# A change to a kernel

A Trainium2 kernel in raw Bass. Each change is traced through the code before it is run; then its result is given, and at the end why.

## The inputs

From the reference program:

~~~python
D_MODEL = 1024
BATCH = 1
SEQ = 512
DEPTH = 2
N_EVEN = (DEPTH + 1) // 2
N_ODD = DEPTH // 2
RMS_EPS = 1e-6
ROPE_THETA = 10000.0
Q_BLOCK = 128
GRID_W = 64
D_FF = 2816
A_HEADS = 4
A_DH = 64
A_QK = A_HEADS * 2 * A_DH
A_V = A_HEADS * 2 * A_DH
B_HEADS = 8
B_DH = 64
B_W = B_HEADS * B_DH
NA_ROWS = 8
NA_COLS = 16
C_WIDTH = 512
C_BLOCKS = 8
C_BW = C_WIDTH // C_BLOCKS
CONV_W = 4
RG_C = 8.0
D_HEADS = 8
D_NOPE = 64
D_ROPE = 32
D_VDIM = 64
D_Q_RANK = 256
D_KV_RANK = 128
EVEN_IN = 2 * A_QK + A_V + 3 * B_W
EVEN_MIX = A_V + B_W
ODD_IN = 2 * C_WIDTH + D_Q_RANK + D_KV_RANK + D_ROPE
ODD_MIX = C_WIDTH + D_HEADS * D_VDIM
kernel_name = "hybrid_diff_na_rglru_mla_encoder"
~~~

The reference program's inputs, by name, type and shape:

~~~text
x: float32 [1, 512, 1024]
ffn1_norm: float32 [2, 1024]
ffn1_wg: float32 [2, 1024, 2816]
ffn1_wu: float32 [2, 1024, 2816]
ffn1_wd: float32 [2, 2816, 1024]
mix_norm: float32 [2, 1024]
ffn2_norm: float32 [2, 1024]
ffn2_wg: float32 [2, 1024, 2816]
ffn2_wu: float32 [2, 1024, 2816]
ffn2_wd: float32 [2, 2816, 1024]
final_norm: float32 [1024]
ev_w_in: float32 [1, 1024, 3072]
ev_w_out: float32 [1, 1024, 1024]
diff_lam: float32 [1, 4, 64]
diff_subln: float32 [1, 128]
na_rpb: float32 [1, 8, 15, 31]
od_w_in: float32 [1, 1024, 1440]
od_w_out: float32 [1, 1024, 1024]
conv_w: float32 [1, 4, 512]
conv_b: float32 [1, 512]
rg_wa: float32 [1, 2, 8, 64, 64]
rg_ba: float32 [1, 2, 512]
rg_wx: float32 [1, 2, 8, 64, 64]
rg_bx: float32 [1, 2, 512]
rg_lam: float32 [1, 2, 512]
mla_gq: float32 [1, 256]
mla_gkv: float32 [1, 128]
mla_wuq: float32 [1, 256, 768]
mla_wukv: float32 [1, 128, 1024]
~~~

## The kernel

This version passes the check below. Parts that the changes do not touch are left out, as marked.

~~~python
from contextlib import ExitStack
import numpy as np
import concourse.bass as bass
from concourse import mybir
ACT = mybir.ActivationFunctionType
ALU = mybir.AluOpType
AX = mybir.AxisListType.X
F32 = mybir.dt.float32
F32R = mybir.dt.float32r
P = 128
SEQ, D, FF = 512, 1024, 2816
KD = D // P
TT = SEQ // P
NF = FF // P
PAIRS = NF // 2
UNIT = 2048
EPS = 1e-6
GRID_R, GRID_C = 8, 64
WIN = 32
WSTART = (0, 8, 24, 32)
# ... lines 21 to 26 left out
U_EVEN = FFN_UNITS
U_ODD = U_FFN[2] + FFN_UNITS
N_UNITS = 4 * FFN_UNITS + EVEN_UNITS + ODD_UNITS
NS = 3
RP = PAIRS - NS
HALF = SEQ // 2
# ... lines 33 to 35 left out
STEPS = ((0, A11, B11), (0, A12, B21), (0, S2, S2), (0, S3, S3), (0, S1, S1), (0, S4, B22), (1, A11, B11),
         (0, A22, S4), (1, S2, S2), (1, A12, B21), (1, S1, S1), (1, S3, S3), (1, S4, B22), (1, A22, S4))
N_STEP = len(STEPS)
def build_trunk(nc, xT, units, gains, consts, colvec, lamvec, rpb, ident_d, perm_d, rope_a, rope_d, masks_d, out):
    ctx = ExitStack()
    with ctx:
        def sem(name):
            return ctx.enter_context(nc.semaphore(name))
        def sb(name, shape, dt=F32, stack=ctx):
            return stack.enter_context(nc.sbuf_tensor(name, shape, dt))
        x = sb("x", [P, KD, SEQ])
        xg_mem = ExitStack()
        xgh = sb("xgh", [P, KD, SEQ], F32R, xg_mem)
        xgl = sb("xgl", [P, KD, SEQ], F32R, xg_mem)
# ... lines 50 to 54 left out
        rB = sb("rB", [P, SEQ])
# ... lines 56 to 59 left out
        ident = sb("ident", [P, P])
# ... lines 61 to 78 left out
        even_mem = ExitStack()
        oA = sb("oA", [P, 4, SEQ], F32, even_mem)
# ... lines 81 to 93 left out
        aTh = sb("aTh", [P, 2, TT, 2 * P], F32R, aT_mem)
        aTl = sb("aTl", [P, 2, TT, 2 * P], F32R, aT_mem)
        aT_mem.close()
# ... lines 97 to 102 left out
        diff_mem.close()
        qbh = sb("qbh", [P, 4, SEQ], F32R, even_mem)
        qbl = sb("qbl", [P, 4, SEQ], F32R, even_mem)
        kbh = sb("kbh", [P, 4, SEQ], F32R, even_mem)
        kbl = sb("kbl", [P, 4, SEQ], F32R, even_mem)
# ... lines 108 to 119 stand in the diff
        ra = sb("ra", [P, 8, SEQ], F32, odd_mem)
        gc = sb("gc", [P, 4, SEQ], F32, odd_mem)
        rg_mem = ExitStack()
        u_mem = ExitStack()
        uh = sb("uh", [P, 4, SEQ], F32R, u_mem)
        ul = sb("ul", [P, 4, SEQ], F32R, u_mem)
        u_mem.close()
# ... lines 127 to 130 left out
        rg_mem.close()
# ... lines 132 to 163 left out
        ps = ctx.enter_context(nc.psum_tensor("ps", [P, 8, 512], F32))
        C_EPS, C_NLAM, C_KR = 0, 1, 2
        C_RN = 4
        C_NMX, C_SUM, C_REC, C_CF = 12, 16, 20, 24
# ... lines 168 to 170 left out
        recs = small[:, 80:88]
        V_CW, V_CB, V_BA, V_BX, V_LAM, V_GQ, V_GKV, V_SUB = 0, 16, 20, 28, 36, 44, 46, 47
        def col(c, n=1):
            return small[:, c:c + n]
# ... lines 175 to 185 left out
        w_half = sem("w_half")
# ... lines 187 to 213 left out
        def split_hi(act, c, p=0, n=UNIT):
            act.wait_ge(raw_in[c % 2], 16 * p + 16 * (c // 2 + 1))
            if c >= 2:
                act.wait_ge(w_half, 4 * p + 2 * (c - 1))
            nc.scalar.activation(wh[:, c % 2, 0:n], raw[:, c % 2, 0:n], ACT.Copy).then_inc(w_hi, 1)
        def split_lo(dve, c, p=0, n=UNIT):
            dve.wait_ge(w_hi, 2 * p + c + 1)
            nc.vector.tensor_tensor(wl[:, c % 2, 0:n], raw[:, c % 2, 0:n], wh[:, c % 2, 0:n].bitcast(F32),
                                    ALU.subtract).then_inc(w_lo, 1)
        def quarter(q):
            return slice(q * UNIT // 4, (q + 1) * UNIT // 4)
        def split_hi_part(act, c, q, nth):
# ... lines 226 to 228 left out
            ins = nc.scalar.activation(wh[:, c % 2, quarter(q)], raw[:, c % 2, quarter(q)], ACT.Copy)
            ins.then_inc(w_hi if q == 3 else w_hi_part, 1)
        def split_lo_part(pool, c, q, nth):
# ... lines 232 to 236 left out
            ins = nc.gpsimd.tensor_tensor(wl[:, c % 2, quarter(q)], raw[:, c % 2, quarter(q)],
# ... lines 238 to 242 left out
        def three(dst, lh, ll, rh, rl, first, last, onto=False):
            nc.tensor.matmul(dst, lh, rh, start=first, stop=False, skip_group_check=onto)
            nc.tensor.matmul(dst, lh, rl, start=False, stop=False, skip_group_check=onto)
            return nc.tensor.matmul(dst, ll, rh, start=False, stop=last, skip_group_check=onto)
        def block_T(pe, dst, c, m, width=P, step=256, nt=KD, m_step=P):
            s = c % 2
            for k in range(nt):
                o = k * step + m * m_step
                mm = three(dst, wh[:, s, o:o + width], wl[:, s, o:o + width],
                           xgh[:, k, :], xgl[:, k, :], k == 0, k == nt - 1)
            return mm
# ... lines 254 to 266 left out
        def finish_dve(dve, n, scale, last_unit, held=KD, split=None):
# ... lines 268 to 697 left out
        arms_done = sem("arms_done")
        rsa_done = sem("rsa_done")
        oan_done = sem("oan_done")
        mix_hi = sem("mix_hi")
        mix_lo = sem("mix_lo")
        mask_in = sem("mask_in")
        qb32_done = sem("qb32_done")
        qb_hi = sem("qb_hi")
        qb_lo = sem("qb_lo")
        vt_done = sem("vt_done")
        vb_hi = sem("vb_hi")
        vb_lo = sem("vb_lo")
# ... lines 710 to 760 left out
        STEP_SEMS = ("scores", "max", "exp", "rec", "turned", "hi", "lo", "pv")
        SN = {n: sem("n_" + n) for n in STEP_SEMS + ("scores_read", "o_hi", "o_lo")}
        SM = {n: sem("m_" + n) for n in STEP_SEMS + ("o",)}
        n_norm = sem("n_norm")
        n_norm2 = sem("n_norm2")
# ... lines 766 to 806 left out
        BE = U_EVEN
# ... lines 808 to 821 left out
        def diff_scores_pe(pe, i):
# ... lines 823 to 825 left out
            for m in range(2):
                r = slice(64 * m, 64 * m + 64)
                three(ps[:, b + m, :], qah[r, a, t * P:(t + 1) * P], qal[r, a, t * P:(t + 1) * P],
                      kah[r, a, :], kal[r, a, :], True, True).then_inc(sa_done, 1)
        def diff_max_dve(dve, i):
            b = 2 * (i % 2)
            dve.wait_ge(sa_done, 2 * i + 2)
            nc.vector.tensor_reduce(col(C_NMX + b, 2), ps[:, b:b + 2, :], AX, ALU.max,
                                    negate=True).then_inc(mxa_done, 1)
        def diff_exp_act(act, i):
            act.wait_ge(mxa_done, i + 1)
            if i >= 2:
                act.wait_ge(ta_done, i - 1)
            for m in range(2):
# ... lines 840 to 853 stand in the diff
                    diff_scores_pe(pe, i)
                j = i - 2
                if 0 <= j < 16:
# ... lines 857 to 861 left out
                    for k in range(TT):
                        mm = nc.tensor.transpose(ps[:, 4 + j % 2, k * P:(k + 1) * P],
                                                 eA[:, j % 2, 0, k * P:(k + 1) * P], ident[:, :])
# ... lines 865 to 878 left out
        def diff_act(act):
            for i in range(21):
                j = i - 2
                if 0 <= j < 16:
# ... lines 883 to 885 left out
                    nc.scalar.activation(aT_of(aTh, j), bank_of(j), ACT.Copy).then_inc(ah_done, 1)
                u = (i - 4) // 2
                if i % 2 and 0 <= u < 8:
                    act.wait_ge(pa_done, u + 1)
                    nc.scalar.activation(oA[:, u // 2, 2 * P * (u % 2):2 * P * (u % 2 + 1)],
                                         ps[:, 6 + u % 2, 0:2 * P], ACT.Copy).then_inc(oa_done, 1)
# ... lines 892 to 912 left out
        def diff_dve(dve):
            for i in range(20):
# ... lines 915 to 920 left out
                if 0 <= j < 16:
                    dve.wait_ge(ah_done, j + 1)
                    nc.vector.tensor_tensor(aT_of(aTl, j), bank_of(j), aT_of(aTh, j).bitcast(F32),
                                            ALU.subtract).then_inc(al_done, 1)
# ... lines 925 to 932 left out
        def diff_norm_act(act, a0):
            for a in (a0, a0 + 1):
                act.wait_ge(oa_done, 2 * a + 2)
                if a >= 2:
                    act.wait_ge(oan_done, a - 1)
                nc.scalar.activation(sqt[:, a % 2, :], oA[:, a, :], ACT.Square).then_inc(ssa_done, 1)
        def diff_sqrt_act(act, a0):
            for a in (a0, a0 + 1):
                act.wait_ge(asum_done, a + 1)
                nc.scalar.activation(sqt[:, a % 2, :], ps[:, 4 + a, :], ACT.Sqrt, bias=col(C_EPS),
                                     scale=1.0 / P).then_inc(arms_done, 1)
        def diff_norm_dve(dve, a):
            dve.wait_ge(arms_done, a + 1)
            nc.vector.reciprocal(sqt[:, a % 2, :], sqt[:, a % 2, :]).then_inc(rsa_done, 1)
            dve.wait_ge(rsa_done, a + 1)
            nc.vector.scalar_tensor_tensor(oA[:, a, :], oA[:, a, :], vec(V_SUB), sqt[:, a % 2, :],
                                           ALU.mult, ALU.mult).then_inc(oan_done, 1)
        def na_step(i):
            tp, h = i // 8, i % 8
            return tp, h, h // 2, slice(64 * (h % 2), 64 * (h % 2) + 64)
        def na_tile(i, t):
            tp = i // 8
            inner = t != tp
            return inner, (slice(0, 3) if inner else slice(0, 2) if tp == 0 else slice(1, 3))
        def na_probs(i, t):
# ... lines 958 to 964 stand in the diff
                pe.wait_ge(SN["scores_read"], i - 1)
            for t in range(2):
                w, q0 = WSTART[2 * tp + t], (2 * tp + t) * P
                keys = [k[rows, hp, :].rearrange("p (r c) -> p r c", r=GRID_R)[:, :, w:w + WIN]
# ... lines 969 to 1010 stand in the diff
            b, k = z // 4, z % 4
            c = BE + 12 + b // 4
            s = c % 2
            if k == 0:
# ... lines 1015 to 1020 stand in the diff
            mm = three(ps[:, 7, :], wh[:, s, o:o + P], wl[:, s, o:o + P], xgh[:, k, :], xgl[:, k, :], k == 0, k == 3)
            if k == 3:
                mm.then_inc(*((w_half, 2) if b % 4 == 3 else (wo_done, 1)))
        def wo_first_dve(dve, b):
            if b % 4 == 3:
                dve.wait_ge(w_half, 2 * (BE + 12 + b // 4 + 1))
            else:
                dve.wait_ge(wo_done, b - b // 4 + 1)
            nc.vector.tensor_tensor(x[:, b, :], ps[:, 7, :], x[:, b, :], ALU.add).then_inc(wo_read, 1)
        def wo_second_pe(pe):
            for b in range(KD):
                c = BE + 14 + b // 4
                s = c % 2
                pe.wait_ge(w_lo, c + 1)
                if b == 0:
                    pe.wait_ge(SN["lo"], 32)
                if b == 7:
                    pe.wait_ge(wo_read, 8)
                for k in range(4):
                    if b == 0:
                        pe.wait_ge(SN["o_lo"], (10, 12, 14, 16)[k])
                    o = k * 512 + (b % 4) * P
                    mm = three(ps[:, b, :], wh[:, s, o:o + P], wl[:, s, o:o + P],
                               xgh[:, 4 + k, :], xgl[:, 4 + k, :], k == 0, k == 3)
                    if b == 4 and k == 0:
# ... lines 1046 to 1052 stand in the diff
                act.wait_ge(pn_zero, 1)
            for t in range(2):
# ... lines 1055 to 1091 stand in the diff
            b = 2 * (i % 2)
            dve.wait_ge(bm_done, 2 if tp == 0 else 3 + h)
            dve.wait_ge(SN["scores"], 2 * i + 2)
# ... lines 1095 to 1148 stand in the diff
            n = heads.stop - heads.start
            rel = relb[:, heads, ::-1, w0:(w0 - WIN if w0 >= WIN else None):-1]
            mk = mask[:, kind:kind + 1, :].broadcast_to([P, 8 * n, WIN])
            nc.gpsimd.tensor_tensor(bm[:, slot, heads, :, :], rel, mk.rearrange("p (h j) c -> p h j c", h=n),
                                    ALU.add).then_inc(bm_done, 1)
        def na_pool(pool):
            pool.wait_ge(mask_in, 65 * 16)
            pool.wait_ge(al_done, 16)
            pool.wait_ge(oa_done, 8)
            nc.gpsimd.memset(pN[:, :, 0:3 * P], 0.0).then_inc(pn_zero, 1)
# ... lines 1159 to 1169 stand in the diff
                    pool.wait_ge(SN["scores_read"], j + 1)
                    bm_pool(pool, 0, 2, slice(j, j + 1))
        def mla_step(i):
            h, q0 = i // 2, 2 * P * (i % 2)
            return h, h // 2, slice(64 * (h % 2), 64 * (h % 2) + 64), q0
        def mla_bank(i):
            return 4 if i % 2 else 6
        def mla_scores_pe(pe, i, half):
            h, hp, rows, q0 = mla_step(i)
            b, v = h // 4, h % 4 // 2
            turned = slice(64, P) if h % 2 == 0 else slice(0, 64)
            nope = [(qb[rows, hp, q0:q0 + 2 * P], kb[rows, hp, :])
                    for qb, kb in ((qnh, knh), (qnh, knl), (qnl, knh))]
            rope = [(qb[turned, b, q0:q0 + 2 * P], kb[turned, v, :])
                    for qb, kb in ((qrh, krh), (qrh, krl), (qrl, krh))]
            if half == 0:
                pe.wait_ge(qn_lo, hp + 1)
                pe.wait_ge(kn_lo, hp + 1)
                pe.wait_ge(r_lo, 3 + b)
                if i >= 2:
                    pe.wait_ge(SM["exp"], 2 * (i - 1))
# ... lines 1191 to 1196 left out
            for s in range(3):
                for t in range(2):
# ... lines 1199 to 1203 left out
                    if i == 0 and half == 0 and s == 0 and t == 0:
                        mm.then_inc(w_half, 2)
        def mla_pe(pe):
            for i in range(19):
# ... lines 1208 to 1227 left out
                if 0 <= j < 16:
                    _, hp, _, _ = mla_step(j)
# ... lines 1230 to 1247 left out
        def mla_act(act):
            for i in range(20):
                j = i - 4
                if j >= 0:
                    _, hp, rows, q0 = mla_step(j)
# ... lines 1253 to 1277 left out
        def mla_max_dve(dve, i):
            b = 2 * (i % 2)
            dve.wait_ge(SM["scores"], 2 * i + 2)
            nc.vector.tensor_reduce(col(C_NMX + b, 2), ps[:, mla_bank(i):mla_bank(i) + 2, :], AX, ALU.max,
                                    negate=True).then_inc(SM["max"], 1)
        def mla_dve(dve):
            for i in range(18):
                j = i - 1
                if 0 <= j < 16:
                    rec = recs[:, 2 * (j % 2):2 * (j % 2) + 2]
# ... lines 1288 to 1304 left out
        def mla_pool(pool):
            for j in range(16):
                pool.wait_ge(SM["rec"], j + 1)
                for t in range(2):
                    rec = recs[:, 2 * (j % 2) + t:2 * (j % 2) + t + 1]
# ... lines 1310 to 1336 left out
        def even_load(act):
            act.wait_ge(x_new, 8)
            for dst, src in ((cosA, rope_a[0:P, :]), (sinA, rope_a[P:2 * P, :]), (permA, perm_d[:, 0:P])):
                act.dma_start(dst[:, :], src).then_inc(even_in, 16)
# ... lines 1341 to 1348 left out
        def even_pe(pe):
            pe.wait_ge(w_lo, BE + 1)
# ... lines 1351 to 1353 left out
            for i in range(2, 8):
# ... lines 1355 to 1358 left out
                block_T(pe, ps[:, qa_bank(i), :], c, i % 2).then_inc(w_half, 1)
# ... lines 1360 to 1363 left out
            for v in range(2):
                c = BE + 4 + v
                pe.wait_ge(w_lo, c + 1)
                for t in range(TT):
# ... lines 1368 to 1374 left out
                    if t % 2:
                        mm.then_inc(w_half, 1)
                    if v == 0 and t == 0:
                        rot_pe(pe, 7)
                if v == 0:
                    pe.wait_ge(qa_lo, 8)
# ... lines 1381 to 1409 stand in the diff
            even_load(act)
            for i in range(8):
                c = BE + i // 2
                if i % 2 == 0:
                    split_hi(act, c + 1)
# ... lines 1415 to 1417 left out
                if i == 1:
                    act.wait_ge(lam_done, 2)
                    nc.scalar.activation(col(C_LAM, 2), col(C_LAM, 2), ACT.Exp).then_inc(lam_exp, 1)
                if i >= 1:
                    qa_hi_act(act, i - 1)
            split_hi(act, BE + 5)
            qa_hi_act(act, 7)
            for v in range(2):
                c = BE + 4 + v
                if v:
                    split_hi(act, c + 1)
                for t in range(TT):
                    act.wait_ge(w_half, 2 * c + t // 2 + 1)
                    act.wait_ge(rcol_read, 1)
                    nc.scalar.activation(vah[:, t, v * 256:v * 256 + 256], ps[:, 4 + t, 0:256], ACT.Copy,
                                         scale=col(C_RN + t)).then_inc(va_hi, 1)
                if v == 0:
                    diff_exp_act(act, 0)
# ... lines 1436 to 1465 stand in the diff
            nc.scalar.activation(dst, qs[:, i % 2, :], ACT.Copy, scale=QS if i < 4 else 1.0).then_inc(qa_hi, 1)
        def even_dve(dve):
            dve.wait_ge(even_in, 64)
            nc.vector.tensor_tensor(lamp, lamb.rearrange("p (a b e) -> p a b e", a=2, b=2)[:, :, 0, :],
# ... lines 1470 to 1472 left out
            nc.vector.tensor_reduce(col(C_LAM, 2), lamp, AX, ALU.add).then_inc(lam_done, 1)
            for i in range(8):
                c = BE + i // 2
                if i % 2 == 0:
                    split_lo(dve, c + 1)
# ... lines 1478 to 1480 left out
                dve.wait_ge(w_half, 2 * c + i % 2 + 1)
                if i >= 2:
                    dve.wait_ge(qc_done, i - 1)
                nc.vector.tensor_tensor(q32[:, i % 2, :], ps[:, qa_bank(i), :], rB[:, :], ALU.mult).then_inc(q32_done, 1)
                if i >= 1:
                    qa_dve(dve, i - 1)
                if i == 3:
                    dve.wait_ge(lam_exp, 1)
                    nc.vector.scalar_tensor_tensor(col(C_NLAM), col(C_LAM + 1), -LAM_INIT, col(C_LAM),
                                                   ALU.add, ALU.subtract).then_inc(lam_done, 1)
# ... lines 1491 to 1493 left out
                    nc.vector.tensor_copy(col(C_RN, 4), ps[:, 5, 0:4]).then_inc(rcol_read, 1)
            split_lo(dve, BE + 5)
            qa_dve(dve, 7)
            for v in range(2):
                c = BE + 4 + v
                if v:
                    split_lo(dve, c + 1)
                for t in range(TT):
                    dve.wait_ge(va_hi, 4 * v + t + 1)
                    nc.vector.scalar_tensor_tensor(val[:, t, v * 256:v * 256 + 256], ps[:, 4 + t, 0:256],
                                                   col(C_RN + t), vah[:, t, v * 256:v * 256 + 256].bitcast(F32),
                                                   ALU.mult, ALU.subtract).then_inc(va_lo, 1)
                    if v == 1 and t == 0:
                        dve.wait_ge(lam_done, 4)
                        diff_rec_dve(dve, 0)
                    if v == 1 and t == 2:
                        diff_comb_dve(dve, 0)
                if v == 0:
# ... lines 1512 to 1524 stand in the diff
                elif i >= 10:
# ... lines 1526 to 1547 stand in the diff
            finish_dve(dve, 2, 1.0, BE + 15, held=4, split=BE + 16)
        def vb_lo_dve(dve, i):
# ... lines 1550 to 1556 stand in the diff
            if i >= 2:
                dve.wait_ge(qa_lo, i - 1)
            nc.vector.tensor_tensor(qs[:, i % 2, :], ps[:, 2 + i % 2, :], sinA[:, :], ALU.mult).then_inc(qs_done, 1)
            dve.wait_ge(qc_done, i + 1)
            dve.wait_ge(qs_done, i + 1)
            nc.vector.tensor_tensor(qs[:, i % 2, :], qs[:, i % 2, :], qc[:, i % 2, :], ALU.add).then_inc(qr_done, 1)
            dve.wait_ge(qa_hi, i + 1)
            hi, lo = (t_[:, i % 4, :] for t_ in ((qah, qal) if i < 4 else (kah, kal)))
            nc.vector.scalar_tensor_tensor(lo, qs[:, i % 2, :], QS if i < 4 else 1.0, hi.bitcast(F32),
                                           ALU.mult, ALU.subtract).then_inc(qa_lo, 1)
# ... lines 1567 to 1578 left out
        INB = ([(BO + i // 2, i % 2, P) for i in range(4)] + [(BO + 2, 0, P), (BO + 2, 1, P), (BO + 3, 0, P),
# ... lines 1580 to 1582 left out
        def odd_block_pe(pe, i):
            c, m, rows = INB[i]
# ... lines 1585 to 1589 left out
            block_T(pe, ps[0:rows, i % 4, :], c, m, width=rows).then_inc(w_half, 1)
# ... lines 1591 to 1674 left out
        def odd_act(act):
# ... lines 1676 to 1694 left out
            for z, n in enumerate((256, 128)):
                act.wait_ge(cs_done, 2)
                nc.scalar.activation(sqt[:, z, :], ps[:, z, :], ACT.Sqrt, bias=col(C_EPS),
                                     scale=1.0 / n).then_inc(cstd_done, 1)
            u_hi_act(3)
            for g in range(8):
                c, d = g // 2, g % 2
                for kind in range(2):
                    act.wait_ge(gate_done, 2 * g + kind + 1) if (g, kind) != (7, 1) else                         act.wait_ge(w_half, 2 * (U_GATE + 1))
                    dst = (ra, iu)[kind][:, g, :]
# ... lines 1705 to 1769 left out
            def evac(i):
                c, m, rows = INB[i]
                dst = (xcp[:, i, 1:SEQ + 1] if i < 4 else cq[:, i - 4, :] if i < 7 else kpe[:, :] if i == 7
                       else gc[:, i - 8, :])
                dve.wait_ge(w_half, 2 * c + m + 1)
                nc.vector.tensor_tensor(dst, ps[0:rows, i % 4, :], rB[0:rows, :], ALU.mult).then_inc(in_read, 1)
# ... lines 1776 to 1971 left out
        def _(pool):
# ... lines 1973 to 1981 left out
        def _(pe):
# ... lines 1983 to 1991 left out
        def _(act):
# ... lines 1993 to 2012 left out
        def _(dve):
# ... lines 2014 to 2064 left out
def window_masks():
    m = np.full((3, 16, 8, WIN), NEG, np.float32)
    for k, t in ((0, 0), (1, 1), (2, 3)):
        for c in range(16):
            lo = min(max(16 * t + c - 8, 0), GRID_C - 16) - WSTART[t]
            m[k, c, :, lo:lo + 16] = 0.0
    return m.transpose(1, 2, 0, 3).reshape(P, 3 * WIN)
def kernel(**inputs):
# ... lines 2073 to 2076 left out
    parts = []
# ... lines 2078 to 2112 left out
    arrays = {
        "xT": i["x"][0].T, "units": units, "gains": np.concatenate([channels(g) for g in norms], axis=1),
        "consts": small, "colvec": colvec, "lamvec": i["diff_lam"][0].reshape(-1), "rpb": rpb.reshape(-1),
        "ident": np.eye(P, dtype=np.float32), "perm": perm, "rope_a": rope_rows(64, P, 0),
# ... lines 2117 to 2123 stand in the diff
    r = run_bass_kernel_spmd(nc, [{"in_" + k: v for k, v in arrays.items()}], core_ids=[0])
    return np.ascontiguousarray(r.results[0]["outT"].T)[None]
~~~

## The check

Each version is built for the chip and then run in the instruction-level simulator with its race detector on. The run must end, and the outputs must be finite and agree with the reference within bounds. A version can fail by a data race, a semaphore race, a deadlock, NaN or inf, wrong values, a read of memory that it has not written, or a refusal by the build. The simulator fills memory that was never written with NaN and refuses most reads of bytes that still belong to an earlier tile.

## Change 1, to the kernel above

~~~diff
--- before.py
+++ after.py
@@ -108,12 +108,10 @@
         vbh = sb("vbh", [P, TT, 512], F32R, even_mem)
         vbl = sb("vbl", [P, TT, 512], F32R, even_mem)
         pN = sb("pN", [P, 2, 5 * P], F32, even_mem)
-        qb_mem = ExitStack()
-        qb32 = sb("qb32", [P, 2, SEQ], F32, qb_mem)
-        qb_mem.close()
         bTh = sb("bTh", [P, 2, 3, 2 * P], F32R, even_mem)
         bTl = sb("bTl", [P, 2, 3, 2 * P], F32R, even_mem)
         bm = sb("bm", [P, 2, 8, 8, WIN], F32, even_mem)
+        qb32 = sb("qb32", [P, 2, SEQ], F32, even_mem)
         sB = sqt[:, :, :].rearrange("p s (h k) -> p s h k", h=2)
         even_mem.close()
         odd_mem = ExitStack()
@@ -840,14 +838,28 @@
                 nc.scalar.activation(eA[:, i % 2, m, :], ps[:, 2 * (i % 2) + m, :], ACT.Exp,
                                      bias=col(C_NMX + 2 * (i % 2) + m),
                                      accum_out=col(C_SUM + 2 * (i % 2) + m)).then_inc(ea_done, 1)
+        def na_bank(i):
+            return i % 2 if i < 9 else 7
+        def vt_bank(i):
+            return {8: 2, 9: 6, 10: 6, 11: 7}[i]
         def na_block_pe(pe, i):
             c = BE + 6 + i // 2
             pe.wait_ge(w_lo, c + 1)
-            if i >= 2:
+            if i >= 9:
+                pe.wait_ge(qb32_done, i)
+            elif i >= 2:
                 pe.wait_ge(qb32_done, i - 1)
             else:
                 pe.wait_ge(ea_done, 32)
-            block_T(pe, ps[:, i % 2, :], c, i % 2).then_inc(w_half, 1)
+            block_T(pe, ps[:, na_bank(i), :], c, i % 2).then_inc(w_half, 1)
+        def vt_pe(pe, i):
+            pe.wait_ge(qb32_done, i + 1)
+            if i >= 10:
+                pe.wait_ge(vb_lo, i - 8)
+            for t in range(TT):
+                mm = nc.tensor.transpose(ps[:, vt_bank(i), t * P:(t + 1) * P],
+                                         qb32[:, i % 2, t * P:(t + 1) * P], ident[:, :])
+            mm.then_inc(vt_done, 1)
         def diff_pe(pe):
             for i in range(19):
                 if 2 <= i < 16:
@@ -958,7 +970,7 @@
             return pN[:, i % 2, 0:3 * P] if na_tile(i, t)[0] else pN[:, i % 2, 3 * P:5 * P]
         def na_window(i, t):
             return pN[:, i % 2, 64:64 + 8 * WIN] if na_tile(i, t)[0] else pN[:, i % 2, 3 * P:5 * P]
-        NA_SPLITS = {3 + q: (BE + 13, q, 0) for q in range(4)} | {11 + q: (BE + 14, q, 1) for q in range(4)}
+        NA_SPLITS = {5 + q: (BE + 13, q, 0) for q in range(4)} | {11 + q: (BE + 14, q, 1) for q in range(4)}
         def na_scores_pe(pe, i):
             tp, h, hp, rows = na_step(i)
             if i >= 2:
@@ -969,42 +981,72 @@
                         for k in (kbh, kbl)]
                 q = [k[rows, hp, q0:q0 + P] for k in (qbh, qbl)]
                 three(ps[:, 4 + i % 2, t * 8 * WIN:(t + 1) * 8 * WIN], *q, *keys, True, True).then_inc(SN["scores"], 1)
+        def na_turn_pe(pe, j):
+            for t in range(2):
+                z = 2 * j + t
+                inner, kk = na_tile(j, t)
+                pe.wait_ge(n_norm2 if inner else n_norm, j + 1)
+                if z == 0:
+                    pe.wait_ge(qb32_done, 9)
+                if z == 2:
+                    pe.wait_ge(vb_lo, 1)
+                if z >= 3:
+                    pe.wait_ge(SN["lo"], z - 2)
+                for k in range(kk.stop - kk.start):
+                    mm = nc.tensor.transpose(ps[:, z % 3, k * P:(k + 1) * P],
+                                             na_probs(j, t)[:, k * P:(k + 1) * P], ident[:, :])
+                mm.then_inc(SN["turned"], 1)
+        def na_values_pe(pe, j):
+            tp, _, hp, _ = na_step(j)
+            pe.wait_ge(SN["lo"], 2 * j + 2)
+            if j == 1:
+                pe.wait_ge(vb_lo, 3)
+            if j == 2:
+                pe.wait_ge(vb_lo, 4)
+            if j >= 2:
+                pe.wait_ge(SN["o_lo"], j - 1)
+            outer = slice(0, P) if tp == 0 else slice(P, 2 * P)
+            inner = slice(P, 2 * P) if tp == 0 else slice(0, P)
+            parts = [(tp, slice(0, 2 * P)), (tp + 1, slice(0, 2 * P)), (2 - 2 * tp, inner)]
+            for n, (kk, cs) in enumerate(parts):
+                v = [k[:, tp + kk, hp * P:(hp + 1) * P] for k in (vbh, vbl)]
+                mm = three(ps[:, 3 + 3 * (j % 2), cs], *v, bTh[:, j % 2, kk, cs], bTl[:, j % 2, kk, cs], n == 0, n == 2)
+            mm.then_inc(SN["pv"], 1)
+        def na_start_pe(pe):
+            pe.wait_ge(qb_lo, 8)
+            pe.wait_ge(arms_done, 4)
+            na_scores_pe(pe, 0)
+            na_scores_pe(pe, 1)
+            vt_pe(pe, 8)
+            na_block_pe(pe, 9)
+            na_turn_pe(pe, 0)
+            na_scores_pe(pe, 2)
+            vt_pe(pe, 9)
+            na_block_pe(pe, 10)
+            na_turn_pe(pe, 1)
+            na_scores_pe(pe, 3)
+            na_values_pe(pe, 0)
+            vt_pe(pe, 10)
+            na_block_pe(pe, 11)
+            na_turn_pe(pe, 2)
+            na_scores_pe(pe, 4)
+            na_values_pe(pe, 1)
+            vt_pe(pe, 11)
+        WO_STEPS = [0, 4, 7, 10] + [10 + 2 * k for k in range(1, 12)]
+        WO_READ = (6, 8, 9, 11, 13, 15, 17, 19)
         def na_pe(pe):
-            for i in range(19):
+            for i in range(5, 19):
+                z0, z1 = WO_STEPS[i - 5], WO_STEPS[i - 4]
                 j = i - 2
-                if 0 <= j < 16:
-                    if j == 0:
-                        pe.wait_ge(qb32_done, 12)
-                        pe.wait_ge(vb_lo, 4)
-                    for t in range(2):
-                        z = 2 * j + t
-                        inner, kk = na_tile(j, t)
-                        pe.wait_ge(n_norm2 if inner else n_norm, j + 1)
-                        if z >= 3:
-                            pe.wait_ge(SN["lo"], z - 2)
-                        for k in range(kk.stop - kk.start):
-                            mm = nc.tensor.transpose(ps[:, z % 3, k * P:(k + 1) * P],
-                                                     na_probs(j, t)[:, k * P:(k + 1) * P], ident[:, :])
-                        mm.then_inc(SN["turned"], 1)
-                if 2 <= i < 16:
+                if j < 16:
+                    na_turn_pe(pe, j)
+                if i < 16:
                     na_scores_pe(pe, i)
-                if 3 <= i:
-                    wo_first_pe(pe, 2 * (i - 3))
-                j = i - 3
-                if 0 <= j < 16:
-                    tp, _, hp, _ = na_step(j)
-                    pe.wait_ge(SN["lo"], 2 * j + 2)
-                    if j >= 2:
-                        pe.wait_ge(SN["o_lo"], j - 1)
-                    outer = slice(0, P) if tp == 0 else slice(P, 2 * P)
-                    inner = slice(P, 2 * P) if tp == 0 else slice(0, P)
-                    parts = [(tp, slice(0, 2 * P)), (tp + 1, slice(0, 2 * P)), (2 - 2 * tp, inner)]
-                    for n, (kk, cs) in enumerate(parts):
-                        v = [k[:, tp + kk, hp * P:(hp + 1) * P] for k in (vbh, vbl)]
-                        mm = three(ps[:, 3 + 3 * (j % 2), cs], *v, bTh[:, j % 2, kk, cs], bTl[:, j % 2, kk, cs], n == 0, n == 2)
-                    mm.then_inc(SN["pv"], 1)
-                if 3 <= i:
-                    wo_first_pe(pe, 2 * (i - 3) + 1)
+                for z in range(z0, (z0 + z1) // 2):
+                    wo_first_pe(pe, z)
+                na_values_pe(pe, i - 3)
+                for z in range((z0 + z1) // 2, z1):
+                    wo_first_pe(pe, z)
         def grid_cols(ap, tp):
             return ap.rearrange("p (r c) -> p c r", r=GRID_R)[:, 32 * tp:32 * tp + 32, :]
         def wo_first_pe(pe, z):
@@ -1015,6 +1057,8 @@
                 pe.wait_ge(w_lo, c + 1)
                 if b:
                     pe.wait_ge(wo_read, b)
+                else:
+                    pe.wait_ge(vb_lo, 4)
             if b == 0:
                 pe.wait_ge(mix_lo, k + 1)
             o = k * 512 + (b % 4) * P
@@ -1046,7 +1090,7 @@
                         mm.then_inc(y_done, 1)
                 mm.then_inc(*((w_half, 2) if b % 4 == 3 else (y_done, 1)))
         def na_exp_act(act, i):
-            act.wait_ge(SN["max"], i + 1)
+            act.wait_ge(SN["scores_read"], i + 1)
             if i >= 2:
                 act.wait_ge(SN["turned"], 2 * (i - 1))
             if i == 0:
@@ -1055,37 +1099,33 @@
                 c = 2 * (i % 2) + t
                 nc.scalar.activation(na_window(i, t).rearrange("p (c j) -> p j c", j=8),
                                      sB[:, i % 2, t, :].rearrange("p (j c) -> p j c", j=8),
-                                     ACT.Exp, bias=col(C_NMX + c),
+                                     ACT.Exp, bias=col(C_NMX + c), scale=-1.0,
                                      accum_out=col(C_SUM + c)).then_inc(SN["exp"], 1)
+        def na_hi_act(act, j):
+            if j >= 2:
+                act.wait_ge(SN["pv"], j - 1)
+            for t in range(2):
+                z = 2 * j + t
+                kk = na_tile(j, t)[1]
+                n = kk.stop - kk.start
+                act.wait_ge(SN["turned"], z + 1)
+                nc.scalar.activation(bTh[:, j % 2, kk, t * P:(t + 1) * P],
+                                     ps[:, z % 3, 0:n * P].rearrange("p (k q) -> p k q", k=n),
+                                     ACT.Copy).then_inc(SN["hi"], 1)
+        def na_out_act(act, j):
+            tp, _, hp, rows = na_step(j)
+            act.wait_ge(SN["pv"], j + 1)
+            nc.scalar.activation(grid_cols(xgh[rows, 4 + hp, :], tp),
+                                 ps[rows, 3 + 3 * (j % 2), 0:2 * P].rearrange("p (c r) -> p c r", r=GRID_R),
+                                 ACT.Copy).then_inc(SN["o_hi"], 1)
         def na_act(act):
-            for i in range(20):
-                j = i - 2
-                if 0 <= j < 16:
-                    if j >= 2:
-                        act.wait_ge(SN["pv"], j - 1)
-                    for t in range(2):
-                        z = 2 * j + t
-                        kk = na_tile(j, t)[1]
-                        n = kk.stop - kk.start
-                        act.wait_ge(SN["turned"], z + 1)
-                        nc.scalar.activation(bTh[:, j % 2, kk, t * P:(t + 1) * P],
-                                             ps[:, z % 3, 0:n * P].rearrange("p (k q) -> p k q", k=n),
-                                             ACT.Copy).then_inc(SN["hi"], 1)
-                j = i - 4
-                if j >= 0:
-                    tp, _, hp, rows = na_step(j)
-                    act.wait_ge(SN["pv"], j + 1)
-                    nc.scalar.activation(grid_cols(xgh[rows, 4 + hp, :], tp),
-                                         ps[rows, 3 + 3 * (j % 2), 0:2 * P].rearrange("p (c r) -> p c r", r=GRID_R),
-                                         ACT.Copy).then_inc(SN["o_hi"], 1)
+            for i in range(5, 20):
+                if i < 18:
+                    na_hi_act(act, i - 2)
+                na_out_act(act, i - 4)
                 if i in NA_SPLITS:
                     split_hi_part(act, *NA_SPLITS[i])
-                if i < 4:
-                    a = i
-                    act.wait_ge(oan_done, a + 1)
-                    act.wait_ge(w_half, 2 * (BE + 12))
-                    nc.scalar.activation(xgh[:, a, :], oA[:, a, :], ACT.Copy).then_inc(mix_hi, 1)
-                if 2 <= i < 16:
+                if i < 16:
                     na_exp_act(act, i)
         def na_max_dve(dve, i):
             tp, h, _, _ = na_step(i)
@@ -1095,54 +1135,48 @@
             if i >= 2:
                 dve.wait_ge(SN["exp"], 2 * (i - 1))
             both = slice(None) if tp == 0 else slice(None, None, -1)
-            nc.vector.tensor_tensor(sB[:, i % 2, :, :], ps[:, 4 + i % 2, :].rearrange("p (s k) -> p s k", s=2),
-                                    bm[:, both, h, :, :].rearrange("p s j c -> p s (j c)"),
-                                    ALU.add).then_inc(SN["scores_read"], 1)
-            dve.wait_ge(SN["scores_read"], i + 1)
-            nc.vector.tensor_reduce(col(C_NMX + b, 2), sB[:, i % 2, :, :], AX, ALU.max,
-                                    negate=True).then_inc(SN["max"], 1)
+            if i < 2:
+                dve.wait_ge(oan_done, 3 + i)
+            biased = bm[:, both, h, :, :].rearrange("p s j c -> p s (j c)")
+            for t in range(2):
+                ins = nc.vector.tensor_tensor_reduce(sB[:, i % 2, t, :], ps[:, 4 + i % 2, 256 * t:256 * t + 256], biased[:, t, :],
+                                                     -1.0, 3.0e38, ALU.add, ALU.min, col(C_NMX + b + t))
+            ins.then_inc(SN["scores_read"], 1)
+        def na_rec_dve(dve, j):
+            rec = recs[:, 2 * (j % 2):2 * (j % 2) + 2]
+            dve.wait_ge(SN["exp"], 2 * j + 2)
+            if j >= 2:
+                dve.wait_ge(n_norm2, j - 1)
+                dve.wait_ge(n_norm, j - 1)
+            nc.vector.reciprocal(rec, col(C_SUM + 2 * (j % 2), 2)).then_inc(SN["rec"], 1)
+        def na_lo_dve(dve, j):
+            for t in range(2):
+                z = 2 * j + t
+                kk = na_tile(j, t)[1]
+                n = kk.stop - kk.start
+                dve.wait_ge(SN["hi"], z + 1)
+                nc.vector.tensor_tensor(bTl[:, j % 2, kk, t * P:(t + 1) * P],
+                                        ps[:, z % 3, 0:n * P].rearrange("p (k q) -> p k q", k=n),
+                                        bTh[:, j % 2, kk, t * P:(t + 1) * P].bitcast(F32),
+                                        ALU.subtract).then_inc(SN["lo"], 1)
+        def na_out_dve(dve, j):
+            tp, _, hp, rows = na_step(j)
+            dve.wait_ge(SN["o_hi"], j + 1)
+            nc.vector.tensor_tensor(grid_cols(xgl[rows, 4 + hp, :], tp),
+                                    ps[rows, 3 + 3 * (j % 2), 0:2 * P].rearrange("p (c r) -> p c r", r=GRID_R),
+                                    grid_cols(xgh[rows, 4 + hp, :], tp).bitcast(F32),
+                                    ALU.subtract).then_inc(SN["o_lo"], 1)
         def na_dve(dve):
-            for i in range(20):
-                if i >= 5 and i % 2:
-                    wo_first_dve(dve, (i - 5) // 2)
-                j = i - 1
-                if 0 <= j < 16:
-                    rec = recs[:, 2 * (j % 2):2 * (j % 2) + 2]
-                    t = j // 8
-                    dve.wait_ge(SN["exp"], 2 * j + 2)
-                    if j >= 2:
-                        dve.wait_ge(n_norm2, j - 1)
-                        dve.wait_ge(n_norm, j - 1)
-                    nc.vector.reciprocal(rec, col(C_SUM + 2 * (j % 2), 2)).then_inc(SN["rec"], 1)
-                    dve.wait_ge(SN["rec"], j + 1)
-                    nc.vector.tensor_scalar(na_window(j, t), na_window(j, t), rec[:, t:t + 1], None,
-                                            ALU.mult).then_inc(n_norm, 1)
-                if 2 <= i < 16:
+            for i in range(5, 20):
+                if i in WO_READ:
+                    wo_first_dve(dve, WO_READ.index(i))
+                if i < 17:
+                    na_rec_dve(dve, i - 1)
+                if i < 16:
                     na_max_dve(dve, i)
-                j = i - 2
-                if 0 <= j < 16:
-                    for t in range(2):
-                        z = 2 * j + t
-                        kk = na_tile(j, t)[1]
-                        n = kk.stop - kk.start
-                        dve.wait_ge(SN["hi"], z + 1)
-                        nc.vector.tensor_tensor(bTl[:, j % 2, kk, t * P:(t + 1) * P],
-                                                ps[:, z % 3, 0:n * P].rearrange("p (k q) -> p k q", k=n),
-                                                bTh[:, j % 2, kk, t * P:(t + 1) * P].bitcast(F32),
-                                                ALU.subtract).then_inc(SN["lo"], 1)
-                j = i - 4
-                if j >= 0:
-                    tp, _, hp, rows = na_step(j)
-                    dve.wait_ge(SN["o_hi"], j + 1)
-                    nc.vector.tensor_tensor(grid_cols(xgl[rows, 4 + hp, :], tp),
-                                            ps[rows, 3 + 3 * (j % 2), 0:2 * P].rearrange("p (c r) -> p c r", r=GRID_R),
-                                            grid_cols(xgh[rows, 4 + hp, :], tp).bitcast(F32),
-                                            ALU.subtract).then_inc(SN["o_lo"], 1)
-                if 1 <= i < 5:
-                    a = i - 1
-                    dve.wait_ge(mix_hi, a + 1)
-                    nc.vector.tensor_tensor(xgl[:, a, :], oA[:, a, :], xgh[:, a, :].bitcast(F32),
-                                            ALU.subtract).then_inc(mix_lo, 1)
+                if i < 18:
+                    na_lo_dve(dve, i - 2)
+                na_out_dve(dve, i - 4)
         def bm_pool(pool, slot, kind, heads):
             t = (0, 1, 3)[kind]
             w0 = 47 - (WSTART[t] - 16 * t + 16)
@@ -1159,11 +1193,11 @@
             bm_pool(pool, 0, 0, slice(0, 8))
             bm_pool(pool, 1, 1, slice(0, 8))
             for j in range(16):
-                t = 1 - j // 8
                 pool.wait_ge(SN["rec"], j + 1)
-                nc.gpsimd.tensor_tensor(na_window(j, t), na_window(j, t),
-                                        recs[:, 2 * (j % 2) + t:2 * (j % 2) + t + 1].broadcast_to([P, 8 * WIN]),
-                                        ALU.mult).then_inc(n_norm2, 1)
+                for t in range(2):
+                    nc.gpsimd.tensor_tensor(na_window(j, t), na_window(j, t),
+                                            recs[:, 2 * (j % 2) + t:2 * (j % 2) + t + 1].broadcast_to([P, 8 * WIN]),
+                                            ALU.mult).then_inc(n_norm2 if na_tile(j, t)[0] else n_norm, 1)
                 if j in NA_SPLITS:
                     split_lo_part(pool, *NA_SPLITS[j])
                 if j < 8:
@@ -1381,29 +1415,15 @@
                     diff_scores_pe(pe, 0)
                     diff_scores_pe(pe, 1)
             diff_pe(pe)
-            for i in range(1, 13):
-                if i < 12:
-                    na_block_pe(pe, i)
-                if i == 10:
-                    pe.wait_ge(qb_lo, 8)
-                    pe.wait_ge(arms_done, 4)
-                    na_scores_pe(pe, 0)
-                    na_scores_pe(pe, 1)
-                if i in (2, 3, 6, 7):
-                    a = (2, 3, 6, 7).index(i)
-                    if i == 2:
+            for i in range(1, 9):
+                na_block_pe(pe, i)
+                if i in (1, 2, 5, 6):
+                    a = (1, 2, 5, 6).index(i)
+                    if i == 1:
                         pe.wait_ge(al_done, 16)
                         pe.wait_ge(oa_done, 8)
                     diff_norm_pe(pe, a)
-                j = i - 1
-                if j >= 8:
-                    pe.wait_ge(qb32_done, j + 1)
-                    if j >= 10:
-                        pe.wait_ge(vb_lo, j - 9)
-                    for t in range(TT):
-                        mm = nc.tensor.transpose(ps[:, 2 + j % 2, t * P:(t + 1) * P],
-                                                 qb32[:, j % 2, t * P:(t + 1) * P], ident[:, :])
-                    mm.then_inc(vt_done, 1)
+            na_start_pe(pe)
             na_pe(pe)
             wo_second_pe(pe)
         def even_act(act):
@@ -1436,30 +1456,45 @@
                     diff_exp_act(act, 1)
             diff_act(act)
             diff_norm_act(act, 0)
-            for i in range(12):
+            for i in range(8):
                 c = BE + 6 + i // 2
                 if i and i % 2 == 0:
                     split_hi(act, c + 1)
-                if i in (4, 8):
-                    diff_sqrt_act(act, i // 2 - 2)
-                if i == 6:
+                if i in (3, 7):
+                    diff_sqrt_act(act, i // 2 - 1)
+                if i == 5:
                     diff_norm_act(act, 2)
-                if i == 11:
-                    na_exp_act(act, 0)
-                    na_exp_act(act, 1)
-                if i < 8:
-                    dst = (qbh if i < 4 else kbh)[:, i % 4, :]
-                    act.wait_ge(qb32_done, i + 1)
-                    nc.scalar.activation(dst, qb32[:, i % 2, :], ACT.Copy).then_inc(qb_hi, 1)
-                else:
-                    f = i - 8
-                    act.wait_ge(vt_done, f + 1)
-                    nc.scalar.activation(vbh[:, :, f * P:(f + 1) * P],
-                                         ps[:, 2 + i % 2, :].rearrange("p (t f) -> p t f", t=TT),
-                                         ACT.Copy).then_inc(vb_hi, 1)
+                dst = (qbh if i < 4 else kbh)[:, i % 4, :]
+                act.wait_ge(qb32_done, i + 1)
+                nc.scalar.activation(dst, qb32[:, i % 2, :], ACT.Copy).then_inc(qb_hi, 1)
+            split_hi(act, BE + 11)
+            vb_hi_act(act, 8)
+            na_exp_act(act, 0)
+            na_exp_act(act, 1)
+            na_hi_act(act, 0)
+            na_exp_act(act, 2)
+            split_hi(act, BE + 12)
+            vb_hi_act(act, 9)
+            na_hi_act(act, 1)
+            na_exp_act(act, 3)
+            vb_hi_act(act, 10)
+            na_hi_act(act, 2)
+            na_exp_act(act, 4)
+            for a in range(4):
+                act.wait_ge(oan_done, a + 1)
+                act.wait_ge(w_half, 2 * (BE + 12))
+                nc.scalar.activation(xgh[:, a, :], oA[:, a, :], ACT.Copy).then_inc(mix_hi, 1)
+            vb_hi_act(act, 11)
+            na_out_act(act, 0)
             na_act(act)
             split_hi(act, BE + 15)
             finish_act(act, 2, BE + 15, held=4, split=BE + 16)
+        def vb_hi_act(act, i):
+            f = i - 8
+            act.wait_ge(vt_done, f + 1)
+            nc.scalar.activation(vbh[:, :, f * P:(f + 1) * P],
+                                 ps[:, vt_bank(i), :].rearrange("p (t f) -> p t f", t=TT),
+                                 ACT.Copy).then_inc(vb_hi, 1)
         def qa_hi_act(act, i):
             dst = (qah if i < 4 else kah)[:, i % 4, :]
             act.wait_ge(qr_done, i + 1)
@@ -1512,13 +1547,8 @@
                     diff_max_dve(dve, 0)
                     diff_max_dve(dve, 1)
             diff_dve(dve)
-            for i in range(12):
+            def evac(i):
                 c = BE + 6 + i // 2
-                if i and i % 2 == 0:
-                    split_lo(dve, c + 1)
-                if i == 11:
-                    na_max_dve(dve, 0)
-                    na_max_dve(dve, 1)
                 dve.wait_ge(w_half, 2 * c + i % 2 + 1)
                 if 2 <= i < 10:
                     dve.wait_ge(qb_lo, i - 1)
@@ -1526,22 +1556,49 @@
                     dve.wait_ge(vt_done, i - 9)
                 if i < 4 or i >= 8:
                     nc.vector.scalar_tensor_tensor(qb32[:, i % 2, :].rearrange("p (c r) -> p r c", r=GRID_R),
-                                                   ps[:, i % 2, :].rearrange("p (r c) -> p r c", r=GRID_R),
+                                                   ps[:, na_bank(i), :].rearrange("p (r c) -> p r c", r=GRID_R),
                                                    QS if i < 4 else 1.0,
                                                    rB[:, :].rearrange("p (r c) -> p r c", r=GRID_R),
                                                    ALU.mult, ALU.mult).then_inc(qb32_done, 1)
                 else:
-                    nc.vector.tensor_tensor(qb32[:, i % 2, :], ps[:, i % 2, :], rB[:, :],
+                    nc.vector.tensor_tensor(qb32[:, i % 2, :], ps[:, na_bank(i), :], rB[:, :],
                                             ALU.mult).then_inc(qb32_done, 1)
-                if i < 8:
-                    dve.wait_ge(qb_hi, i + 1)
-                    hi, lo = (t_[:, i % 4, :] for t_ in ((qbh, qbl) if i < 4 else (kbh, kbl)))
-                    nc.vector.tensor_tensor(lo, qb32[:, i % 2, :], hi.bitcast(F32), ALU.subtract).then_inc(qb_lo, 1)
-                if i in (4, 5, 8, 9):
-                    diff_norm_dve(dve, (4, 5, 8, 9).index(i))
-                if i >= 9:
-                    vb_lo_dve(dve, i - 1)
+            for i in range(8):
+                if i and i % 2 == 0:
+                    split_lo(dve, BE + 7 + i // 2)
+                evac(i)
+                dve.wait_ge(qb_hi, i + 1)
+                hi, lo = (t_[:, i % 4, :] for t_ in ((qbh, qbl) if i < 4 else (kbh, kbl)))
+                nc.vector.tensor_tensor(lo, qb32[:, i % 2, :], hi.bitcast(F32), ALU.subtract).then_inc(qb_lo, 1)
+                for a in {3: (0,), 4: (1,), 7: (2, 3)}.get(i, ()):
+                    diff_norm_dve(dve, a)
+            split_lo(dve, BE + 11)
+            evac(8)
+            na_max_dve(dve, 0)
+            na_max_dve(dve, 1)
+            vb_lo_dve(dve, 8)
+            na_rec_dve(dve, 0)
+            na_rec_dve(dve, 1)
+            evac(9)
+            na_max_dve(dve, 2)
+            na_lo_dve(dve, 0)
+            split_lo(dve, BE + 12)
+            vb_lo_dve(dve, 9)
+            evac(10)
+            na_rec_dve(dve, 2)
+            na_max_dve(dve, 3)
+            na_lo_dve(dve, 1)
+            vb_lo_dve(dve, 10)
+            evac(11)
+            na_rec_dve(dve, 3)
+            na_max_dve(dve, 4)
+            na_lo_dve(dve, 2)
+            for a in range(4):
+                dve.wait_ge(mix_hi, a + 1)
+                nc.vector.tensor_tensor(xgl[:, a, :], oA[:, a, :], xgh[:, a, :].bitcast(F32),
+                                        ALU.subtract).then_inc(mix_lo, 1)
             vb_lo_dve(dve, 11)
+            na_out_dve(dve, 0)
             na_dve(dve)
             dve.wait_ge(w_lo, BE + 15)
             split_lo(dve, BE + 15)
@@ -1550,7 +1607,7 @@
             f = i - 8
             dve.wait_ge(vb_hi, f + 1)
             nc.vector.tensor_tensor(vbl[:, :, f * P:(f + 1) * P],
-                                    ps[:, 2 + i % 2, :].rearrange("p (t f) -> p t f", t=TT),
+                                    ps[:, vt_bank(i), :].rearrange("p (t f) -> p t f", t=TT),
                                     vbh[:, :, f * P:(f + 1) * P].bitcast(F32), ALU.subtract).then_inc(vb_lo, 1)
         def qa_dve(dve, i):
             dve.wait_ge(rot_done, i + 1)
@@ -2117,7 +2174,7 @@
         "rope_d": rope_rows(32, P, 0), "masks": window_masks(),
     }
     arrays = {k: np.ascontiguousarray(v) for k, v in arrays.items()}
-    nc = bacc.Bacc("TRN2", target_bir_lowering=False, num_devices=1)
+    nc = bacc.Bacc("TRN2", target_bir_lowering=False, num_devices=1, dynamic_dma_scratch_size=4096)
     args = [nc.dram_tensor("in_" + k, v.shape, mybir.dt.from_np(v.dtype), kind="ExternalInput").ap() for k, v in arrays.items()]
     args.append(nc.dram_tensor("outT", (D, SEQ), F32, kind="ExternalOutput").ap())
     build_trunk(nc, *args)
~~~

### Trace

1. The hunks, in order.
- Memory: `qb32` leaves its overlay on `bTh` and goes after `bm` in `even_mem`.
- Block banks: `na_bank` gives i%2 below 9, else 7. `vt_bank` gives 2, 6, 6, 7. `vt_pe` is new.
- `NA_SPLITS`: BE+13 moves from steps 3..6 to 5..8.
- PE: the `na_pe` body becomes `na_turn_pe`, `na_values_pe` and `na_start_pe`, which interleaves steps 0..4 with blocks 9..11. `WO_STEPS` spreads the wo matmuls, and wo block 0 gains `vb_lo` 4.
- ACT: exp waits on `scores_read` and uses scale -1. The helpers are split out.
- DVE: add plus max becomes two `tensor_tensor_reduce`. `WO_READ` sets the x additions.
- Pool: it normalizes both tiles, on `n_norm` and `n_norm2`.
- `even_pe`, `even_act`, `even_dve`: diff norms move earlier, and evacuation becomes `evac`.
- Builder: `dynamic_dma_scratch_size=4096`.

2. `qb32` space and life. Under the old overlay, `bTh` written by `na_hi_act(0)` would have destroyed `qb32` slots still to be transposed for blocks 9..11. The new place is disjoint from `bTh`, `bTl` and `bm`. Growth is at most 2·512·4 = 4096 bytes per partition, and the scratch request falls to 4096 from a default that the Trainium skill gives as 16 KiB on its SBUF page, so 12 KiB returns. The full total is not printed. The declarations of the diff tensors that may alias the new address are left out, as is whether Pool issues large DMAs; neither is guessed at.

3. `qb32` slots. `evac(8)` waits `qb_lo` 7 (block 6 used slot 0) and `evac(9)` waits 8. `evac(10)` waits `vt_done` 1 and `evac(11)` waits 2, so transposes 8 and 9 have read slots 0 and 1. Closed.

4. Block and transpose banks.
- Block 8, bank 0: waits `qb32_done` 7, so block 6 was read.
- Block 9, bank 7: last held the norm sum a=3. `pe.wait_ge(arms_done, 4)` precedes it.
- Blocks 10 and 11 wait `qb32_done` 10 and 11, so the previous bank-7 contents were read.
- vt 8, bank 2: the diff scores there ended by `ea_done` 32, waited at block 1.
- vt 9, bank 6: norm sum a=2 was read by `arms_done` 4.
- vt 10, bank 6: waits `vb_lo` 2.
- vt 11, bank 7: waits `qb32_done` 12 and `vb_lo` 3.
- wo block 0, bank 7: waits `vb_lo` 4.
Closed by those counts.

5. Turn, score and value banks. z=0 in bank 0 waits `qb32_done` 9. z=1 in bank 1 follows block 7, already evacuated. z=2 in bank 2 waits `vb_lo` 1. z=3 waits `lo` 1, and so on. Values 0 use bank 3, free since `ea_done` 32. Values 1 use bank 6 and wait `vb_lo` 3, which is the reading of vt 10. Values 2 wait `vb_lo` 4 and `o_lo` 1. Are `vbh` columns present? Steps 0 and 1 use hp 0, written under `vb_lo` 1, waited at z=2 before values 0. Step 2 uses hp 1, covered by 4. Closed.

6. Deadlock in the start, first trips. After scores 0 and 1, PE needs `qb32_done` 9. DVE reaches `evac(8)` once block 8 is done, after `split_lo(BE+11)`, whose hi ACT issues right after its loop. DVE then runs max 0 and 1, for which Pool has no DVE-later dependency in `bm_done` 2. PE issues vt 8, ACT `vb_hi` 8, exp 0 and exp 1; DVE `vb_lo` 8, rec 0 and rec 1; Pool norms; PE turn 0. `evac(9)` needs block 9, issued before turn 0. Max 2 needs scores 2, issued after turn 0, which needs rec 0, already past. No cycle.

7. Start, middle. ACT exp 2 waits `scores_read` 3 and `turned` 2. `split_hi(BE+12)` waits `w_half` 2(BE+11), which block 9 completes. PE turn 1 needs `lo` 1, from DVE `na_lo_dve(0)`, which precedes that split. `evac(10)` needs block 10, which needs only `w_lo` BE+12, given by `split_lo(BE+11)`. Max 3 needs scores 3, after turn 1, after rec 1. vt 10 needs `vb_lo` 2, which DVE gives before `evac(10)`. Block 11 needs `qb32_done` 11, given there.

8. Start, last. Turn 2 z=5 needs `lo` 3, from `na_lo_dve(1)`, fed by ACT `na_hi_act(1)` before exp 3. Values 1 need `lo` 4 and `vb_lo` 3; DVE gives both before `evac(11)`. Max 4 needs `exp` 6 and scores 4. `na_hi_act(2)` needs pv 1 and `turned` 6, both issued before scores 4. ACT mixes after `w_half` 2(BE+12), so block 11 has finished reading `xgh`; DVE writes `xgl` only behind `mix_hi`. `na_out_*` into `xgh[4+hp]` comes later still. PE step 5 needs `mix_lo`, `vb_lo` 4 and `o_lo` 1, all before DVE step 5. Closed.

9. wo schedule. `WO_STEPS` has 4+11 = 15 entries, the last 32, and i=18 reads index 14. Starts are 0, 4, 7, 10, 12, ..., 30. Block 1 starts at z=4 in PE step 6; DVE reads block 0 at the head of its step 6. Block 2's z=8 lies after values in PE step 7 and needs `wo_read` 2, at the head of DVE step 8. DVE step 7 asks for scores 7, turn 5 and pv 4, all issued earlier. Block 3's z=12 in step 9 needs the head of DVE step 9: block 2 ended in PE step 8. Block 7's z=28 in step 17 needs index 6 at DVE 17: block 6 ended at z=27 in step 16. Index 7 at DVE 19 follows z=31 in step 18. Closed.

10. Split parts. BE+13 is split on ACT steps 5..8 and Pool j=5..8; z=16, its first use, is PE step 11. Its slot held BE+11, finished at block 11. BE+14 from step 11 reuses BE+12, finished by z=15 in step 10. Pool's `w_lo` increment for BE+13 follows rec 9, hence DVE's for BE+12. Interior waits of the part helpers are left out.

11. Diff norms. ACT sqrt 0 and 1 at step 3 needs PE sums after blocks 1 and 2. ACT squares for a=2,3 at step 5 wait `oan_done` 1 and 2, which DVE gives at steps 3 and 4. PE waits for them after blocks 5 and 6, and DVE through step 4 needs only block 4. Sqrt 2 and 3 land at step 7, before DVE norms 2 and 3. `sB` aliases `sqt`; `dve.wait_ge(oan_done, 3 + i)` orders slots 0 and 1.

12. Arithmetic. `tensor_tensor_reduce` gives, by argument order, `sB` = -(score+bias) and the min of it from 3.0e38, which is -max. Exp of -1·`sB` + (-max) is the intended value. Inputs are one PSUM and one SBUF, so the one-PSUM-input limit of the Trainium skill's PSUM page holds. Shapes are [P,256] for all three. Only the second t increments, but the Trainium skill's TensorE page calls the VectorE queue strict FIFO, and no same-engine read of these results follows. The exact legality and the use of the seed are not stated there.

13. Slot reuse. Exp i waits `turned` 2(i-1), which implies norms and rec of i-2, so `C_SUM` and `pN` are free. Max i waits `exp` 2(i-1) for `C_NMX` and `sB`. Rec j waits both norm counts j-1. Pool increments `n_norm` for outer tiles and `n_norm2` for inner; the turn waits the same way. GpSimd touches only SBUF here. The final steps give rec 15 at i=16, hi and lo 15 at 17, outputs 15 at 19.

14. Weighing. No traced line fails. What remains is the unprinted space total with its aliases and the reduce operand form. The riskiest new access is vt 10/values 1 in bank 6, closed by `pe.wait_ge(vb_lo, i - 8)` and `pe.wait_ge(vb_lo, 3)`. The forecast is a pass.

Verdict before the run: it passes the check (chance of passing: 79 in 100).

### Result

The version passed the check. It also gave the right result on a Trainium2 chip.

## Why change 1 passed

A near version failed with a data race:

~~~text
RaceCondition: Single-core race (core 0)
WRITE(bTh) without proper synchronization with prior op WRITE(qb32) which is DVE instruction #548, but this WRITE is only synchronized with DVE instructions through #546.
Prior Instruction I-11502 : DVE TensorScalarPtr wait:S[qb_lo]>=8 out=[dt.float32@qb32_set+512:[[1024, 128], [1, 8], [8, 64]]] in=[dt.float32@ps_set+3584:[[4096, 128], [1, 512]], 1, dt.float32@rB_set:[[512, 128], [1, 512]]] op0=AluOpType.mult reverse0=False op1=AluOpType.mult reverse1=False apply_transpose=False is_tensor_scalar_addr=False is_scalar_tensor_tensor=True is_tensor_tensor_scan=False negate_second_output=False  update:S[qb32_done]++1
[cut]
~~~

From that version to this one:

~~~diff
--- before.py
+++ after.py
@@ -109,10 +109,8 @@
         vbl = sb("vbl", [P, TT, 512], F32R, even_mem)
         pN = sb("pN", [P, 2, 5 * P], F32, even_mem)
-        qb_mem = ExitStack()
-        qb32 = sb("qb32", [P, 2, SEQ], F32, qb_mem)
-        qb_mem.close()
         bTh = sb("bTh", [P, 2, 3, 2 * P], F32R, even_mem)
         bTl = sb("bTl", [P, 2, 3, 2 * P], F32R, even_mem)
         bm = sb("bm", [P, 2, 8, 8, WIN], F32, even_mem)
+        qb32 = sb("qb32", [P, 2, SEQ], F32, even_mem)
         sB = sqt[:, :, :].rearrange("p s (h k) -> p s h k", h=2)
         even_mem.close()
@@ -2177,5 +2175,5 @@
     }
     arrays = {k: np.ascontiguousarray(v) for k, v in arrays.items()}
-    nc = bacc.Bacc("TRN2", target_bir_lowering=False, num_devices=1)
+    nc = bacc.Bacc("TRN2", target_bir_lowering=False, num_devices=1, dynamic_dma_scratch_size=4096)
     args = [nc.dram_tensor("in_" + k, v.shape, mybir.dt.from_np(v.dtype), kind="ExternalInput").ap() for k, v in arrays.items()]
     args.append(nc.dram_tensor("outT", (D, SEQ), F32, kind="ExternalOutput").ap())
~~~

The riskiest point is the life of `qb32`. The start now interleaves `na_hi_act(act, 0)`, which writes `bTh`, with `evac(9)` to `evac(11)`, which still fill `qb32`.

In the near version `qb32` was opened in `qb_mem`, closed, and `bTh` took the same bytes. The named DVE write is `evac(9)`: it waits `qb_lo` 8, reads `ps_set+3584` (bank 7) and writes `qb32_set+512` (slot 1). For t=1, kk=2, step 0 writes `bTh` elements 640 to 767 per partition, inside slot 1 (512 to 1023).

ACT's `turned` wait reaches DVE through PE, Pool and `SN["rec"]`. `na_rec_dve(dve, 0)` precedes `evac(9)`, so nothing orders that evacuation before the `bTh` write. That ACT instruction is the likely other side; the message does not number it.

`qb32 = sb("qb32", [P, 2, SEQ], F32, even_mem)` after `bm` gives it its own bytes, so the pair no longer meets. The rule comes from the message, and the overlap from the code. Before this change the overlay held because `na_act` wrote `bTh` only after turns behind `pe.wait_ge(qb32_done, 12)` and `pe.wait_ge(vb_lo, 4)`.

The smaller DMA scratch likely makes room for the extra 4096 bytes; that line alone was not run.

The trace in hindsight. The forecast was right. Step 2 decided it, naming the overlay.

Step 2 is false in "slots still to be transposed for blocks 9..11": `na_hi_act(0)` can harm only block 9. `na_lo_dve(dve, 0)` waits `SN["hi"]` 2 before `evac(10)`, which would instead overwrite `bTh` needed by `na_values_pe(pe, 0)`.

Step 7 is false in "needs only `w_lo` BE+12": block 10 also waits `qb32_done` 10, which the earlier `evac(9)` gives, so no cycle follows.

The pass settles the unsummed space and the accepted form of `tensor_tensor_reduce`, which step 12 left open. The aliases in step 2 and the part helpers in step 10 rested on left-out lines.

To carry over. When a change interleaves two phases whose buffers shared bytes by lifetime, compare the first write of the later buffer with the last write and read of the earlier one, and find the wait that orders them or give one its own space.
